# A change to a kernel

A Trainium2 kernel in Tile. Each change is traced through the code before it is run; then its result is given, and at the end why.

## The inputs

From the reference program:

~~~python
D_MODEL = 1024
BATCH = 1
SEQ = 512
DEPTH = 2
DEC_BATCH = 1
DEC_SEQ = 256
PAST_LEN = 128
N_META = 16
D_MIX = D_MODEL
A_WIDTH = 3 * D_MIX // 8
A_HEADS = 6
A_BLOCK = A_WIDTH // A_HEADS
CONV_WIDTH = 4
CONV_LEFT = 2
RG_C = 8.0
B_WIDTH = 3 * D_MIX // 8
B_HEADS = 6
B_HEAD_DIM = B_WIDTH // B_HEADS
HGRN_CHUNK = 64
C_WIDTH = D_MIX - A_WIDTH - B_WIDTH
C_GROUP = 16
C_GROUPS = C_WIDTH // C_GROUP
C_STATE = 64
D_FF = 4 * D_MODEL
EPS = 1e-6
IN_WIDTHS = (A_WIDTH, A_WIDTH, B_WIDTH, B_WIDTH, B_WIDTH, B_WIDTH, B_WIDTH, C_WIDTH)
D_IN = 2 * A_WIDTH + 5 * B_WIDTH + C_WIDTH
kernel_name = "hybrid_bidir_rglru_hgrn2_s5_encoder"
~~~

The reference program's inputs, by name, type and shape:

~~~text
x_prompt: float32 [1, 512, 1024]
x_sample: float32 [1, 256, 1024]
meta_tokens: float32 [16, 1024]
norm_mix: float32 [2, 1024]
w_in: float32 [2, 1024, 2944]
conv_w: float32 [2, 4, 384]
conv_b: float32 [2, 384]
rg_wr: float32 [2, 2, 6, 64, 64]
rg_br: float32 [2, 2, 384]
rg_wi: float32 [2, 2, 6, 64, 64]
rg_bi: float32 [2, 2, 384]
rg_lambda: float32 [2, 2, 384]
hgrn_lb_logits: float32 [2, 2, 384]
s5_a_re: float32 [2, 2, 16, 64]
s5_a_im: float32 [2, 2, 16, 64]
s5_log_dt: float32 [2, 2, 16]
s5_b_re: float32 [2, 2, 16, 64, 16]
s5_b_im: float32 [2, 2, 16, 64, 16]
s5_c_re: float32 [2, 2, 16, 16, 64]
s5_c_im: float32 [2, 2, 16, 16, 64]
s5_d: float32 [2, 256]
s5_glu_w: float32 [2, 256, 256]
s5_glu_b: float32 [2, 256]
mix_gain: float32 [2, 1024]
w_out: float32 [2, 1024, 1024]
norm_mlp: float32 [2, 1024]
w_up: float32 [2, 1024, 4096]
w_down: float32 [2, 4096, 1024]
norm_final: float32 [1024]
~~~

## The kernel

This version passes the check below. Parts that the changes do not touch are left out, as marked.

~~~python
import math
from contextlib import ExitStack, contextmanager
import numpy as np
import concourse.bass as bass
import concourse.tile as tile
from concourse import mybir
F32 = mybir.dt.float32
F32R = mybir.dt.float32r
BF16 = mybir.dt.bfloat16
I32 = mybir.dt.int32
AF = mybir.ActivationFunctionType
ALU = mybir.AluOpType
MULT, ADD, SUB = ALU.mult, ALU.add, ALU.subtract
D = 1024
KD = 8
META = 16
L = 2
DFF = 4096
DIN = 2944
EPS = 1e-6
NTB = 66
XA, GA, XQ, XI, XFF, XFB, XG, XU = 0, 384, 768, 1152, 1536, 1920, 2304, 2688
TWO_PI = 2 * math.pi
MAGIC = 12582912.0
C1 = 6.28125
C2 = float(np.float32(TWO_PI - C1))
C3 = float(TWO_PI - C1 - np.float64(np.float32(TWO_PI - C1)))
GELU_C = 0.044715
ORDER = "hi0 hc0 ri0 rc0 gh0 hf0 hi1 hc1 ri1 rc1 gh1 hf1 hi2 hc2 ri2 rc2 gh2 hf2 si0 sc0 si1 sc1 sf fA fB fC"
def ap(t, off, dims):
    a = t[:] if not isinstance(t, bass.AP) else t
    return bass.AP(a.tensor, a.offset + off, [list(a.ap[0])] + [list(d) for d in dims])
def flat(a):
    names = " ".join("abcdefg"[: len(a.shape) - 1])
    return a.rearrange(f"p {names} -> p ({names})") if len(a.shape) > 2 else a
class Shared:
    def __init__(self, ctx, tc, ins, outs):
        self.tc, self.nc = tc, tc.nc
        self.ins, self.outs = ins, outs
        pool = lambda n, **k: ctx.enter_context(tc.tile_pool(name=n, bufs=1, **k))
        self.cp = pool("c")
        self.dp = pool("dr", space=bass.MemoryType.DRAM)
        self.pp = pool("ps", space=bass.MemoryType.PSUM)
        self.banks = dict(mm=3, hb=3, rb=2)
        self.n = 0
        self.pc = {}
class Stream:
    def __init__(self, ctx, g, name, side, x, y, nx):
        self.g, self.name, self.side = g, name, side
        self.xin, self.yout, self.nx = x, y, nx
        self.T = META + 128 * nx
        self.NC, self.NCH = 2 * nx, self.T // 8
        self.CH = [META + 64 * k for k in range(self.NC)]
        self.halves = tuple((c, min(256 + META * (c == 0), self.T - c), c) for c in range(0, self.T, 256 + META)[: nx // 2]) if nx > 2 else ((0, self.T, 0),)
        self.halves_last = tuple((META + c, 256, c) for c in range(0, self.T - META, 256))
        self.wp = ctx.enter_context(self.tc.tile_pool(name=name + "_w", bufs=1))
        self.op = ctx.enter_context(self.tc.tile_pool(name=name + "_o", bufs=1))
        self.ready = {}
    def __getattr__(self, k):
        return getattr(self.g, k)
    @contextmanager
    def phase(self, name, tags, tmp, bank):
        with ExitStack() as st:
            self.gp = {t: st.enter_context(self.tc.tile_pool(name=f"{self.name}{name}_{t}", bufs=1, side=self.side, reuse_waits="tile")) for t in tags}
            self.tags, self.tmp, self.bank = tags, tmp, bank
            yield
    def _t(self, pool, shape, dt, tag, bufs):
        self.g.n += 1
        return pool.tile(list(shape), dt, tag=tag, name=f"{tag}_{self.g.n}", bufs=bufs)
    def c(self, shape, tag, dt=F32):
        return self._t(self.cp, shape, dt, tag, 1)
    def t(self, tag, shape=None, dt=F32):
        tag = tag or self.tmp
        shape = shape or (128, self.T)
        assert math.prod(shape[1:]) <= self.tags[tag][0], (tag, shape)
        return self._t(self.gp[tag], shape, dt, tag, self.tags[tag][1])
    def s(self, shape=None, dt=F32):
        return self.t(None, shape, dt)
    @contextmanager
    def using(self, tmp, bank):
        was = self.tmp, self.bank
        self.tmp, self.bank = tmp, bank
        yield
        self.tmp, self.bank = was
    def ps(self, tag=None):
        tag = tag or self.bank
        return self._t(self.pp, (128, 512), F32, tag, self.banks[tag])
    def dram(self, shape, tag):
        return self._t(self.dp, shape, F32, tag, 1)
    def buffers(self):
        self.pbd = self.c((128, self.NC, 2, 64), self.name + "pbd")
        self.nc.gpsimd.memset(flat(self.pbd[:]), 0.0)
        self.hdr = [self.dram((128, self.T), f"{self.name}h{k}") for k in range(KD)]
        self.ydr = [self.dram((128, self.T), f"{self.name}y{k}") for k in range(KD)]
    def setup(self):
        nc, g = self.nc, self.g
        ident = g.ident = self.c((128, 128), "ident")
        nc.vector.memset(ident[:], 1.0)
        nc.gpsimd.affine_select(out=ident[:], in_=ident[:], pattern=[[-1, 128]], compare_op=ALU.is_equal, fill=0.0, base=0, channel_multiplier=1)
        g.ones = self.c((128, 1), "ones")
        nc.vector.memset(self.ones[:], 1.0)
        g.bones = self.c((128, 128), "bones")
        nc.vector.memset(self.bones[:], 0.0)
        for h in range(2):
            nc.vector.memset(self.bones[h * 64 : h * 64 + 64, h * 64 : h * 64 + 64], 1.0)
        g.zb = self.c((1, 2), "zb", BF16)
        nc.vector.memset(self.zb[:], 0.0)
        g.consts = {}
        for n, v in (("eps", EPS), ("eps4", 4 * EPS), ("eps16", 16 * EPS), ("halfpi", math.pi / 2)):
            self.consts[n] = t = self.c((128, 1), "k_" + n)
            nc.vector.memset(t[:], v)
        a, b = self.s((128, 64), I32), self.s((128, 64), I32)
        nc.gpsimd.iota(a[:], pattern=[[0, 64]], base=0, channel_multiplier=1)
        nc.gpsimd.iota(b[:], pattern=[[1, 64]], base=0, channel_multiplier=0)
        nc.vector.tensor_scalar(out=a[:], in0=a[:], scalar1=63, scalar2=None, op0=ALU.bitwise_and)
        nc.vector.tensor_tensor(out=a[:], in0=a[:], in1=b[:], op=ALU.bitwise_xor)
        g.masks = {}
        for m in (1, 2, 4, 8, 16, 32):
            mk = self.c((128, 64), f"mk{m}", I32)
            nc.vector.tensor_scalar(out=b[:], in0=a[:], scalar1=2 * m - 0.5, scalar2=None, op0=ALU.is_lt)
            nc.vector.tensor_scalar(out=mk[:], in0=a[:], scalar1=m - 0.5, scalar2=None, op0=ALU.is_gt)
            nc.vector.tensor_tensor(out=mk[:], in0=mk[:], in1=b[:], op=MULT)
            self.masks[m] = mk
        g.eye2 = self.c((32, 16), "eye2")
        nc.vector.tensor_tensor(out=self.eye2[:], in0=ident[0:32, 0:16], in1=ident[0:32, 16:32], op=ADD)
        g.sdr = [
            dict(E=self.dram((4, 2, 128, 2, 2, 128), f"E{l}"), F=self.dram((4, 2, 128, 2, 2, 128), f"F{l}"), W=self.dram((8, 32, 240), f"W{l}"), TB=self.dram((8, 128, 2, 2, NTB), f"TB{l}"), r8=self.c((128, 16), f"r8{l}"))
            for l in range(L)
        ]
    def params(self):
        nc, g, ident = self.nc, self.g, self.ident
        I = self.ins
# ... lines 133 to 142 left out
        ps = self.ps()
# ... lines 144 to 151 left out
        ps = self.ps()
# ... lines 153 to 192 left out
        for n in ("rg_br", "rg_bi", "s5_glu_b"):
            a = self.pc[n]
            self.half[n] = t = self.c((128, a.shape[1]), "h_" + n)
            nc.vector.tensor_scalar(out=t[:], in0=a, scalar1=0.5, scalar2=None, op0=MULT)
    def gate_weights(self, l, i):
        gw = self.t("gw", (128, 2, 2, 128))
        self.nc.gpsimd.memset(flat(gw[:]), 0.0)
        for g, n in ((0, "rg_wr"), (1, "rg_wi")):
            for par in range(2):
                r = slice(par * 64, par * 64 + 64)
                self.nc.sync.dma_start(gw[r, :, g, r], self.ins[n][l, :, 2 * i + par].rearrange("d k j -> k d j"))
        return gw
    def columns(self, n, group, q=None):
        nc = self.nc
# ... lines 207 to 209 left out
        for name, pat in group:
            a = self.ins[name]
            a = a.rearrange("l d (gp g2) p -> (l d gp) (g2 p)", g2=2) if pat is None else a.rearrange(pat, p=128)
            (q or nc.sync).dma_start(r[off : off + a.shape[0], :], a)
            where[name] = (off, a.shape[0])
            off += a.shape[0]
        ps = self.ps()
        nc.tensor.transpose(ps[:, 0:off], r[0:off, :], self.ident[0:off, 0:off])
# ... lines 218 to 221 left out
    def load(self, first):
# ... lines 223 to 234 left out
        h = [self.t("h") for _ in range(KD)]
        self.x = [(self._t(self.op, (128, T), F32R, f"xh{k}", 1), self._t(self.op, (128, T), F32R, f"xl{k}", 1)) for k in range(KD)]
        stat = [self.ps("hb") for _ in self.halves]
        sq = self.c((128, 8), self.name + "sq")
        for b, (c0, w, _) in enumerate(self.halves):
# ... lines 240 to 248 left out
            for k in range(KD):
                ps = self.ps("mm")
# ... lines 251 to 255 left out
                gk = gain[:, k : k + 1]
                hi, lo = self.x[k]
                nc.scalar.activation(hi[:, sl], ps[:, 0:w], AF.Copy, scale=gk)
                nc.vector.scalar_tensor_tensor(out=lo[:, sl], in0=ps[:, 0:w], scalar=gk, in1=hi[:, sl].bitcast(F32), op0=MULT, op1=SUB)
                (nc.vector.tensor_copy, nc.scalar.copy)[k % 2](h[k][:, sl], ps[:, 0:w])
        if first:
            first.params()
        self.r1 = self._t(self.op, (128, T), F32, "r1", 1)
        self.rstd([(x[:, 0:w], c0, w) for x, (c0, w, _) in zip(stat, self.halves)], 1.0 / D, "eps", out=self.r1)
        for k in range(KD):
            nc.sync.dma_start(self.hdr[k][:], h[k][:])
    def final(self, m, t):
# ... lines 268 to 271 left out
                nc.sync.dma_start(self.gain[b][:], self.ins["norm_final"][b * 512 : b * 512 + 512].rearrange("(a f) -> a f", a=1).to_broadcast([128, 512]))
            self.done, self.early, self.sq = [], [], None
        self.done.append(t)
        was, self.sq = self.sq, self.s((128, n))
        nc.scalar.activation(self.sq[:], t[:], AF.Square)
        if 0 < m < KD - 1:
            nc.gpsimd.tensor_tensor(out=self.sq[:], in0=self.sq[:], in1=was[:], op=ADD)
        def turn(i, b):
            ps = self.ps("hb")
            for k in range(4):
                nc.tensor.transpose(ps[:, k * 128 : k * 128 + 128], self.done[4 * b + k][:, i * 128 : i * 128 + 128], self.ident[:])
            return ps
        def put(i, b, o):
            (nc.sync, nc.scalar)[b].dma_start(self.yout[0, i * 128 : i * 128 + 128, b * 512 : b * 512 + 512], o[:])
        if m == 3:
            for i in range(nt):
                o = self.t("t", (128, 512))
                nc.vector.tensor_tensor(out=o[:], in0=turn(i, 0)[:], in1=self.gain[0][:], op=MULT)
                self.early.append(o)
        if m == KD - 1:
            ps = self.ps("rb")
            for i in range(nt):
                for j, q in enumerate((was, self.sq)):
                    nc.tensor.matmul(ps[:, i : i + 1], q[:, i * 128 : i * 128 + 128], self.ones[:, 0:1], start=(j == 0), stop=(j == 1))
            st = self.t("t", (128, nt))
            nc.vector.tensor_scalar(out=st[:], in0=ps[:, 0:nt], scalar1=1.0 / D, scalar2=EPS, op0=MULT, op1=ADD)
            nc.vector.reciprocal(st[:], st[:])
            nc.scalar.activation(st[:], st[:], AF.Sqrt)
            for i in range(nt):
                r = st[:, i : i + 1]
                o = self.early[i]
                nc.scalar.activation(o[:], o[:], AF.Copy, scale=r)
                put(i, 0, o)
                o = self.t("t", (128, 512))
                nc.vector.scalar_tensor_tensor(out=o[:], in0=turn(i, 1)[:], scalar=r, in1=self.gain[1][:], op0=MULT, op1=MULT)
                put(i, 1, o)
    def split(self, k, y, gain, rs=None, n=None):
        nc, n = self.nc, n or self.T
        hi = self._t(self.op, (128, n), F32R, f"xh{k}", 1)
        lo = self._t(self.op, (128, n), F32R, f"xl{k}", 1)
        if rs is None:
            nc.scalar.activation(hi[:], y[:], AF.Copy, scale=gain)
            nc.vector.scalar_tensor_tensor(out=lo[:], in0=y[:], scalar=gain, in1=hi[:].bitcast(F32), op0=MULT, op1=SUB)
        else:
            nc.vector.scalar_tensor_tensor(out=y[:], in0=y[:], scalar=gain, in1=rs[:], op0=MULT, op1=MULT)
            nc.scalar.activation(hi[:], y[:], AF.Copy)
            nc.gpsimd.tensor_tensor(out=lo[:], in0=y[:], in1=hi[:].bitcast(F32), op=SUB)
        return hi, lo
    def sumsq(self, ys):
        nc = self.nc
        acc = None
        for y in ys:
            q = self.s()
            nc.scalar.activation(q[:], y[:], AF.Square)
            if acc is not None:
                nc.gpsimd.tensor_tensor(out=q[:], in0=q[:], in1=acc[:], op=ADD)
            acc = q
        return self.total(acc, self.halves)
    def total(self, acc, parts, w=None):
        out = []
        for c0, n, _ in parts:
            ps = self.ps()
            self.nc.tensor.matmul(ps[:, 0:n], ap(self.ones, 0, [[0, 128]]) if w is None else w[:], acc[:, c0 : c0 + n], start=True, stop=True)
            out.append((ps[:, 0:n], c0, n))
        return out
    def rstd(self, pss, scale, eps, out=None):
        r = out or self.s()
        for ps, c0, n in pss:
            self.nc.scalar.activation(r[:, c0 : c0 + n], ps, AF.Ln, scale=scale, bias=self.consts[eps][:])
        self.nc.scalar.activation(r[:], r[:], AF.Exp, scale=-0.5)
        return r
    def wsplit(self, raw):
        hi = self._t(self.wp, raw.shape, F32R, "wh", 2)
        lo = self._t(self.wp, raw.shape, F32R, "wl", 2)
        self.nc.scalar.activation(hi[:], raw, AF.Copy)
        self.nc.gpsimd.tensor_tensor(out=lo[:], in0=raw, in1=hi[:].bitcast(F32), op=SUB)
        return hi, lo
    def raw(self, shape):
        return self._t(self.wp, shape, F32, "wr", 3)
    def product(self, w, xs, halves, evac):
        nc = self.nc
        for b, (c0, n, o) in enumerate(halves):
            ps = self.ps("mm")
            last = len(xs) - 1
            for k, (xh, xl) in enumerate(xs):
                wh, wl = w[k]
                nc.tensor.matmul(ps[:, 0:n], wh, xh[:, c0 : c0 + n], start=(k == 0), stop=False)
                nc.tensor.matmul(ps[:, 0:n], wh, xl[:, c0 : c0 + n], start=False, stop=False)
                nc.tensor.matmul(ps[:, 0:n], wl, xh[:, c0 : c0 + n], start=False, stop=(k == last))
            evac(b, ps[:, 0:n])
    def fetch(self, name, l, c):
        key = name, l, c
        if key not in self.ready:
            raw = self.raw((128, KD, 128))
            self.nc.sync.dma_start(raw[:], self.ins[name][l].rearrange("(k p) f -> p k f", p=128)[:, :, c : c + 128])
            hi, lo = self.wsplit(raw[:])
            self.ready[key] = [(hi[:, k], lo[:, k]) for k in range(KD)]
        return self.ready[key]
    def project(self, l, cols, evacs):
        for c, ev in zip(cols, evacs):
            self.product(self.fetch("w_in", l, c), self.x, self.halves, ev)
    def scaled(self, out):
        def ev(b, ps):
            c0, n, _ = self.halves[b]
            sl = slice(c0, c0 + n)
            self.nc.vector.tensor_tensor(out=out[:, sl], in0=ps, in1=self.r1[:, sl], op=MULT)
        return ev
    def gelu(self, x):
        nc = self.nc
        u = self.s()
        nc.scalar.activation(u[:], x[:], AF.Square)
        nc.vector.scalar_tensor_tensor(out=u[:], in0=u[:], scalar=1.0 / GELU_C, in1=x[:], op0=ADD, op1=MULT)
        nc.scalar.activation(u[:], u[:], AF.Tanh, scale=math.sqrt(2.0 / math.pi) * GELU_C)
        nc.vector.scalar_tensor_tensor(out=x[:], in0=u[:], scalar=1.0, in1=x[:], op0=ADD, op1=MULT)
    def rglru_in(self, l, i):
        nc, T = self.nc, self.T
        xp = self.s((128, T + 3))
        for c0, n in ((0, 2), (T + 2, 1)):
            nc.gpsimd.memset(xp[:, c0 : c0 + n], 0.0)
        gw = self.gate_weights(l, i)
        def ev(b, ps):
            c0, n, _ = self.halves[b]
            nc.vector.tensor_tensor(out=xp[:, c0 + 2 : c0 + 2 + n], in0=ps, in1=self.r1[:, c0 : c0 + n], op=MULT)
        g = self.s()
        self.project(l, (XA + 128 * i, GA + 128 * i), (ev, self.scaled(g)))
        return xp, g, gw
    def rglru(self, l, i, xp, g, gw):
        nc, W = self.nc, self.T
        cw = lambda j: self.pc["conv_w"][:, (l * 4 + j) * 3 + i : (l * 4 + j) * 3 + i + 1]
        xc = self.s()
        nc.scalar.activation(xc[:], xp[:, 0:W], AF.Identity, scale=cw(0), bias=self.pc["conv_b"][:, l * 3 + i : l * 3 + i + 1])
        for j in range(1, 4):
            nc.vector.scalar_tensor_tensor(out=xc[:], in0=xp[:, j : j + W], scalar=cw(j), in1=xc[:], op0=MULT, op1=ADD)
        ts, aq = [], []
        for d in range(2):
            c = (l * 2 + d) * 3 + i
            col = lambda t: t[:, c : c + 1]
            t = [self.s((128, W)) for _ in range(2)]
            for gi, b in ((0, "rg_br"), (1, "rg_bi")):
                for c0, n, _ in self.halves:
                    ps = self.ps()
                    nc.tensor.matmul(ps[:, 0:n], gw[:, d, gi], xc[:, c0 : c0 + n], start=True, stop=True)
                    nc.scalar.activation(t[gi][:, c0 : c0 + n], ps[:, 0:n], AF.Tanh, scale=0.5, bias=col(self.half[b]))
            a, q = self.s((128, W)), self.s((128, W))
            nc.scalar.activation(a[:], t[0][:], AF.Exp, scale=col(self.sn4), bias=col(self.sn4))
            nc.scalar.activation(t[0][:], t[0][:], AF.Tanh, scale=col(self.sp4), bias=col(self.sp4))
            before = nc.scalar.activation(q[:], a[:], AF.Square)
            nc.vector.scalar_tensor_tensor(out=q[:], in0=q[:], scalar=1.0, in1=t[0][:], op0=ADD, op1=MULT)
            nc.vector.scalar_tensor_tensor(out=t[1][:], in0=t[1][:], scalar=1.0, in1=xc[:], op0=ADD, op1=MULT)
            ts.append(t)
            aq.append((a, q))
        self.gelu(g)
        hs = []
        for d in range(2):
            (a, q), t = aq[d], ts[d]
# ... lines 427 to 432 left out
            else:
                rev = lambda x: ap(x, W - 1, [[-1, W]])
                nc.vector.tensor_tensor_scan(out=rev(hh), data0=rev(a), data1=rev(q), initial=0.0, op0=MULT, op1=ADD)
            hs.append(hh)
        nc.gpsimd.tensor_tensor(out=hs[0][:], in0=hs[0][:], in1=hs[1][:], op=ADD)
        nc.vector.tensor_tensor(out=g[:], in0=g[:], in1=hs[0][:], op=MULT)
        return g
    def hgrn_in(self, l, i):
        nc, T = self.nc, self.T
        FP, K2, Q, V = self.t("hd", (128, 2, T)), self.t("hd", (128, 2, T)), self.s(), self.s()
        self.project(l, (XFF + 128 * i, XFB + 128 * i), [self.scaled(K2[:, d]) for d in range(2)])
        for d in range(2):
# ... lines 445 to 454 left out
    def to_tokens(self, src, dst, dstm):
        nc, w = self.nc, 128 * self.nx
        ps = self.ps()
        for k in range(self.nx):
            nc.tensor.transpose(ps[:, k * 128 : k * 128 + 128], src[:, META + 128 * k : META + 128 * k + 128], self.ident[:])
        pm, o = (ps, w) if w < 512 else (None, 0)
        if dstm is not None:
            pm = pm or self.ps()
            nc.tensor.transpose(pm[0:META, o : o + 128], src[:, 0:META], self.ident[:])
        nc.scalar.activation(flat(dst[:]), ps[:, 0:w], AF.Copy)
        if dstm is not None:
            nc.scalar.activation(dstm[:], pm[0:META, o : o + 128], AF.Copy)
# ... lines 467 to 484 left out
    def hgrn(self, l, FP, K2, Q, V):
        nc, tt, T, n = self.nc, self.nc.vector.tensor_tensor, self.T, self.NC
        VT, VTm = self.s((128, self.nx, 128)), self.t("hm", (META, 128))
        self.to_tokens(V, VT, VTm)
        K = self.s()
        tt(out=K[:], in0=K2[:, 0], in1=K2[:, 1], op=ADD)
        P, Pm = self.s((128, 128 * self.nx)), self.t("hn", (META, 2 * META))
        self.scores(K, Q, P, Pm, 0)
        QF = self.t("hd", (128, 2, T))
        tt(out=QF[:], in0=FP[:], in1=ap(Q, 0, [[0, 2], [1, T]]), op=MULT)
        for m in (1, 2, 4, 8, 16, 32):
# ... lines 496 to 505 left out
            self.scores(Km, Qm, P, Pm, m)
        tot = self.t("hn", (128, 2, n))
        nc.vector.tensor_copy(tot[:], ap(FP, META + 63, [[T, 2], [64, n]]))
        KT, KTm = [self.s((128, self.nx, 128)) for _ in range(2)], self.t("hm", (META, 128))
        for d in range(2):
            self.to_tokens(K2[:, d], KT[d], KTm if d == 0 else None)
        SB = self.t("hd", (128, 2, n, 64))
        for d in range(2):
            pss = [self.ps(), self.ps()]
            col = {}
            for k in range(n):
# ... lines 517 to 522 left out
                for h in range(2):
                    hs = slice(h * 64, h * 64 + 64)
                    nc.tensor.matmul(pss[par][hs, at : at + 64], kt[:, hs], vt[:, hs], start=True, stop=True)
            prev = None
            for k in range(n) if d == 0 else range(n - 1, -1, -1):
# ... lines 528 to 539 left out
        O = self.s()
        zero = lambda ps, w: nc.tensor.matmul(ps[:, 0:w], ap(self.zb, 0, [[0, 128]]), ap(self.zb, 0, [[0, w]]), start=True, stop=False, skip_group_check=True)
        mm = lambda out, w, x: nc.tensor.matmul(out, w, x, start=False, stop=False, skip_group_check=True)
        ps, mo = self.ps(), 64 * n
# ... lines 544 to 564 left out
        nc.scalar.activation(q[:], O[:], AF.Square)
        rs = self.rstd(self.total(q, self.halves, self.bones), 1.0 / 64, "eps")
        tt(out=O[:], in0=O[:], in1=rs[:], op=MULT)
        return O
    def hgrn_gate(self, l, i):
        nc = self.nc
        g, t = self.s(), self.s()
        self.project(l, [XG + 128 * i], [self.scaled(g)])
        nc.scalar.activation(t[:], g[:], AF.Tanh, scale=0.5)
        nc.vector.scalar_tensor_tensor(out=g[:], in0=t[:], scalar=1.0, in1=g[:], op0=ADD, op1=MULT)
        return g
    def s5_setup(self, l):
        nc, I, dr = self.nc, self.ins, self.sdr[l]
# ... lines 578 to 580 left out
        are, aim, dt = self.pc["s5_a_re"][:, ls], self.pc["s5_a_im"][:, ls], self.dt[:, ls]
        BRI = self.s((128, 2, 16, 16))
# ... lines 583 to 586 left out
        def sm(w):
            if pools[1] + w > 576:
                pools[:] = [self.s((128, 576)), 0]
            pools[1] += w
            return pools[0][:, pools[1] - w : pools[1]]
        def cmul(o, a, b, t, tt=tt):
            tt(out=t[0], in0=a[1], in1=b[1], op=MULT)
            tt(out=t[1], in0=a[0], in1=b[1], op=MULT)
            tt(out=o[1], in0=a[1], in1=b[0], op=MULT)
            tt(out=o[0], in0=a[0], in1=b[0], op=MULT)
            tt(out=o[0], in0=o[0], in1=t[0], op=SUB)
            tt(out=o[1], in0=o[1], in1=t[1], op=ADD)
# ... lines 599 to 614 left out
        PW = self.s((128, 2, 16, 9))
# ... lines 616 to 621 left out
        for _ in range(3):
# ... lines 623 to 640 left out
        ar1, be, den, t1 = sm(16), [sm(16), sm(16)], sm(16), sm(16)
# ... lines 642 to 673 left out
        CL = self.s((128, 4, 2, 64))
# ... lines 675 to 680 left out
        BD = [self.s((128, 2, 8, 32)) for _ in range(2)]
# ... lines 682 to 687 left out
        CT = self.s((128, 4, 128))
        ps = self.ps()
# ... lines 690 to 692 left out
        for qd in range(4):
            pt = self.ps()
            for d in range(2):
                g0 = 8 * d + 2 * qd
                pwr = lambda ri, n0, st, n: ap(PW, ri * 144 + g0 * 9 + n0, [[9, 2], [st, n], [0, 16]])
                EN, tE = self.s((128, 2, 2, 8, 16)), self.s((128, 2, 2, 8, 16))
                p = [pwr(i, 7 * d, 1 - 2 * d, 8) for i in range(2)]
                bb = [ap(BB, i * 256 + g0 * 16, [[16, 2], [0, 8], [1, 16]]) for i in range(2)]
                cmul([EN[:, i] for i in range(2)], bb, p, [tE[:, i] for i in range(2)])
                FN, tF = self.s((128, 2, 2, 9, 16)), [self.s((128, 2, 9, 16)) for _ in range(2)]
                p = [pwr(i, 8 * d, 1 - 2 * d, 9) for i in range(2)]
                ct = [ap(CT, (2 * d + i) * 128 + 2 * qd * 16, [[16, 2], [0, 9], [1, 16]]) for i in range(2)]
                cmul([FN[:, :, i] for i in range(2)], ct, p, [x[:] for x in tF], (nc.gpsimd if l == 0 else v).tensor_tensor)
                ps = self.ps()
                for g in range(2):
                    for ri in range(2):
                        nc.tensor.transpose(ps[:, (g * 2 + ri) * 128 : (g * 2 + ri) * 128 + 128], flat(EN[:, ri, g]), self.ident[:])
                ET = self.s((128, 2, 2, 128))
                for ri, sg in ((0, 1.0), (1, -1.0)):
                    nc.scalar.activation(ET[:, :, ri], ps[:].rearrange("p (g r f) -> p g r f", g=2, r=2)[:, :, ri], AF.Copy, scale=sg)
                nc.sync.dma_start(dr["E"][qd, d].rearrange("p g r f -> p (g r f)"), flat(ET[:]))
                nc.sync.dma_start(dr["F"][qd, d].rearrange("p g r f -> p (g r) f"), FN[:].rearrange("p g r a b -> p (g r) (a b)")[:, :, (1 - d) * 16 : (9 - d) * 16])
                for g in range(2):
                    for ri in range(2):
                        nc.tensor.matmul(pt[0:32, (g * 2 + d) * 128 : (g * 2 + d) * 128 + 128], BD[d][:, ri, 2 * qd + g], flat(FN[:, g, ri, d : d + 8]), start=(ri == 0), stop=(ri == 1))
            pv = pt[0:32].rearrange("p (g d m h) -> p g d m h", g=2, d=2, m=8)
            W, dg = self.s((32, 2, 15, 16)), self.s((32, 2, 16))
            nc.scalar.activation(W[:, :, 7:15], pv[:, :, 0], AF.Copy)
            nc.scalar.activation(W[:, :, 0:7], pv[:, :, 1, 0:7], AF.Copy)
            tt(out=W[:, :, 7], in0=W[:, :, 7], in1=pv[:, :, 1, 7], op=ADD)
            dc = self.dcol[:, l * 8 + 2 * qd : l * 8 + 2 * qd + 2]
            tt(out=dg[:], in0=self.eye2[:].unsqueeze(1).to_broadcast([32, 2, 16]), in1=dc.unsqueeze(2).to_broadcast([32, 2, 16]), op=MULT)
            tt(out=W[:, :, 7], in0=W[:, :, 7], in1=dg[:], op=ADD)
            nc.sync.dma_start(dr["W"][2 * qd : 2 * qd + 2].rearrange("g p x -> p g x"), W[:].rearrange("p g a b -> p g (a b)"))
    def s5_in(self, l, ft):
        x = self.s()
        self.project(l, [XU + 128 * ft], [self.scaled(x)])
        return x
    def s5(self, l, ft, XUt):
        nc, dr, N = self.nc, self.sdr[l], self.NCH
        tt = nc.vector.tensor_tensor
        ng = min(4, self.tags[self.tmp][0] // 128)
        X = [self.s((N, ng, 8, 16)) for _ in range(8 // ng)]
        for b in range(2):
            ps = self.ps()
            for j in range(4):
                nc.tensor.transpose(ps[0:N, j * 128 : j * 128 + 128], ap(XUt, 7 - b * 4 - j, [[8, N]]), self.ident[:])
            for q, x in enumerate(X):
                nc.scalar.activation(x[:, :, b * 4 : b * 4 + 4], ps[0:N].rearrange("p (j g h) -> p g j h", j=4, g=8)[:, ng * q : ng * q + ng], AF.Copy)
        ZT = [self.s((N, ng, 8, 16)) for _ in range(8 // ng)]
        for gq in range(4):
            gp = ft * 4 + gq
            UT, TB = self.s((128, 256)), self.s((128, 2, 2, NTB))
            TT = UT[:].rearrange("p (g f) -> p g f", g=2)
            U = self.t("su", (128, 2, N))
            if ng == 4:
                E, F = (self.s((128, 2, 2, 128)) for _ in range(2))
                e, f = ([x[:, d] for d in range(2)] for x in (E, F))
                nc.sync.dma_start(flat(E[:]).rearrange("p (d x) -> p d x", d=2), dr["E"][gp // 2, :, :, gp % 2].rearrange("d p r f -> p d (r f)"))
            else:
                e, f = ([self.s((128, 2, 128)) for _ in range(2)] for _ in range(2))
                for d in range(2):
                    nc.sync.dma_start(flat(e[d][:]), dr["E"][gp // 2, d, :, gp % 2].rearrange("p r f -> p (r f)"))
            ps = self.ps()
            for g2 in range(2):
                g = gq * 2 + g2
                nc.tensor.transpose(ps[:, g2 * N : g2 * N + N], flat(X[g // ng][:, g % ng]), self.ident[0:N, 0:N])
            nc.scalar.activation(flat(U[:]), ps[:, 0 : 2 * N], AF.Copy)
            nc.sync.dma_start(flat(TB[:]), flat(dr["TB"][gp]))
            if ng == 4:
                nc.sync.dma_start(flat(F[:]).rearrange("p (d x) -> p d x", d=2), dr["F"][gp // 2, :, :, gp % 2].rearrange("d p r f -> p d (r f)"))
            else:
                for d in range(2):
                    nc.sync.dma_start(flat(f[d][:]), dr["F"][gp // 2, d, :, gp % 2].rearrange("p r f -> p (r f)"))
            w = dr["W"][gp]
            for g2 in range(2):
                nc.sync.dma_start(TT[:, g2], bass.AP(w.tensor, w.offset + g2 * 16 * 240, [[16, 8], [240, 16], [1, 128]]))
            AB = [self.s((128, 2, 2, N)) for _ in range(2)]
            ps = self.ps()
            for d in range(2):
                for ri in range(2):
                    for g2 in range(2):
                        nc.tensor.matmul(ps[g2 * 64 : g2 * 64 + 64, (d * 2 + ri) * N : (d * 2 + ri) * N + N], e[d][:, ri, g2 * 64 : g2 * 64 + 64], U[:, g2], start=True, stop=True)
            o = lambda t, o, s1: ap(t, o, [[2 * N, 2], [s1, 2], [1, N]])
            tb = lambda i: ap(TB, i * 2 * NTB, [[NTB, 2], [0, 2], [1, N]])
            tt(out=o(AB[0], 0, N), in0=o(ps, 0, N), in1=tb(0), op=MULT)
            tt(out=o(AB[1], 0, N), in0=o(ps, N, -N), in1=tb(1), op=MULT)
            v = lambda t, o: ap(t, o, [[2 * N, 2], [1, N]])
            nc.gpsimd.tensor_tensor(out=v(AB[0], 0), in0=v(AB[0], 0), in1=v(AB[1], 0), op=ADD)
            nc.gpsimd.tensor_tensor(out=v(AB[0], N), in0=v(AB[0], N), in1=v(AB[1], N), op=SUB)
            GH = [self.s((128, 2, 2, N)) for _ in range(2)]
            for d in range(2):
                for ri in range(2):
                    x = (d * 2 + ri) * N
                    sc = lambda t: ap(t, x, [[1, N]]) if d == 0 else ap(t, x + N - 1, [[-1, N]])
                    nc.vector.tensor_tensor_scan(out=sc(GH[0]), data0=ap(dr["r8"], 8 * d + gp, [[0, N]]), data1=sc(AB[0]), initial=0.0, op0=MULT, op1=ADD)
            tt(out=o(AB[0], 0, N), in0=o(GH[0], 0, N), in1=tb(0), op=MULT)
            tt(out=o(AB[1], 0, N), in0=o(GH[0], N, -N), in1=tb(1), op=MULT)
            for d in range(2):
                for ri, op in ((0, SUB), (1, ADD)):
                    x = (d * 2 + ri) * N
                    sh = lambda t: ap(t, x + d, [[1, N - 1]])
                    nc.gpsimd.tensor_tensor(out=ap(GH[1], x + 1 - d, [[1, N - 1]]), in0=sh(AB[0]), in1=sh(AB[1]), op=op)
                nc.gpsimd.memset(ap(GH[1], d * 2 * N + (0, N - 1)[d], [[N, 2]]), 0.0)
            for g2 in range(2):
                ps = self.ps()
                r = slice(g2 * 64, g2 * 64 + 64)
                out = ps[0:N, 0:128]
                nc.tensor.matmul(out, U[:, g2], TT[:, g2], start=True, stop=False)
                for d in range(2):
                    for ri in range(2):
                        nc.tensor.matmul(out, GH[1][r, d, ri], f[d][r, ri], start=False, stop=(d == 1 and ri == 1))
                for b, zt in enumerate(ZT):
                    nc.scalar.activation(zt[:, :, gq * 2 + g2], ps[0:N, b * ng * 16 : b * ng * 16 + ng * 16].rearrange("p (j h) -> p j h", j=ng), AF.Copy)
        z = self.s()
        for b in range(2):
            ps = self.ps()
            for j in range(4):
                i = 4 * b + j
                nc.tensor.transpose(ps[:, j * N : j * N + N], flat(ZT[i // ng][:, i % ng]), self.ident[0:N, 0:N])
            nc.scalar.activation(ap(z, b * 4, [[1, 4], [8, N]]), ps[:, 0 : 4 * N].rearrange("p (j c) -> p j c", j=4), AF.Copy)
        self.gelu(z)
        return z
    def s5_glu(self, l, Z):
        nc = self.nc
        gw = [self.s((128, 256)) for _ in range(2)]
        for k in range(2):
            nc.sync.dma_start(gw[k][:], self.ins["s5_glu_w"][l, k * 128 : k * 128 + 128])
        ys = []
        for m in range(2):
            t = self.s()
            for c0, n, _ in self.halves:
                ps = self.ps()
                for k in range(2):
                    nc.tensor.matmul(ps[:, 0:n], gw[k][:, m * 128 : m * 128 + 128], Z[k][:, c0 : c0 + n], start=(k == 0), stop=(k == 1))
                nc.scalar.activation(t[:, c0 : c0 + n], ps[:, 0:n], AF.Tanh, scale=0.25, bias=self.half["s5_glu_b"][:, l * 2 + m : l * 2 + m + 1])
            ys.append(t)
        for t, z in zip(ys, Z):
            nc.vector.scalar_tensor_tensor(out=t[:], in0=t[:], scalar=1.0, in1=z[:], op0=ADD, op1=MULT)
        return ys
    def norm_in(self, l, h):
        gain = self.pc["norm_mix"]
        self.x = [self.split(k, h[k], gain[:, l * KD + k : l * KD + k + 1]) for k in range(KD)]
        self.fetch("w_in", l, XFF)
        pss = self.sumsq(h)
        self.r1 = self._t(self.op, (128, self.T), F32, "r1", 1)
        self.rstd(pss, 1.0 / D, "eps", out=self.r1)
        for k in range(KD):
            self.nc.sync.dma_start(self.hdr[k][:], h[k][:])
    def mix(self, l):
        nc = self.nc
        got = {}
        def finish(k0, nk):
            ys = []
            for k in range(k0, k0 + nk):
                ys.append(self.s())
                nc.sync.dma_start(ys[-1][:], self.ydr[k][:])
            r = self.rstd(self.sumsq(ys), 1.0 / (128 * nk), "eps4" if k0 == 3 else "eps16")
            for k, y in enumerate(ys, k0):
                self.x[k] = self.split(k, y, self.pc["mix_gain"][:, l * KD + k : l * KD + k + 1], r)
        keep = lambda k, y: nc.sync.dma_start(self.ydr[k][:], y[:])
        def step(op, i):
            if op == "hi":
                got["h", i] = self.hgrn_in(l, i)
            elif op == "hc":
# ... lines 858 to 875 left out
        for w in ORDER.split():
            tag = "hs" if w[0] == "h" or w in ("gh0", "gh1", "gh2", "fB") else "ss" if w[0] == "s" and "ss" in self.tags else "rs"
            with self.using(tag, "hb" if tag == "hs" else "rb"):
                if w[0] == "f":
                    finish(*dict(fA=(0, 3), fB=(3, 3), fC=(6, 2))[w])
                else:
                    step(w[:2], int(w[2:] or 0))
    def mix_out(self, l):
# ... lines 884 to 887 left out
        for m in range(KD):
            raw = self.raw((128, KD, 128))
            nc.sync.dma_start(raw[:], src[:, :, m * 128 : m * 128 + 128])
            hi, lo = self.wsplit(raw[:])
            t, res = self.t("h", (128, n)), self.s((128, n))
            nc.sync.dma_start(res[:], self.hdr[m][:, self.T - n : self.T])
            def ev(b, ps, t=t, res=res):
                c0, w, o = halves[b]
                nc.vector.tensor_tensor(out=t[:, o : o + w], in0=ps, in1=res[:, o : o + w], op=ADD)
            self.product([(hi[:, k], lo[:, k]) for k in range(KD)], self.x, halves, ev)
            new.append(t)
        return new
    def mlp(self, l, h):
        nc = self.nc
        n = h[0].shape[1]
        halves = self.halves if n == self.T else tuple((o, w, o) for _, w, o in self.halves_last)
        self.x = [self.split(k, h[k], self.pc["norm_mlp"][:, l * KD + k : l * KD + k + 1], n=n) for k in range(KD)]
        self.fetch("w_up", l, 0)
        down = self.ins["w_down"][l]
        NB = 8
        def ups(b):
            us = []
            for mp in range(2):
                for mi in range(2):
                    c0 = b * 512 + mp * 256 + mi * 128
                    w = self.fetch("w_up", l, c0)
                    t = self.s((128, n))
                    def ev(bb, ps, t=t):
                        sl = slice(halves[bb][0], halves[bb][0] + halves[bb][1])
                        nc.scalar.activation(t[:, sl], ps, AF.Relu)
                        nc.vector.tensor_tensor(out=t[:, sl], in0=t[:, sl], in1=ps, op=MULT)
                    self.product(w, self.x, halves, ev)
                    u = self.t("u", (128, 2, n), F32R)
                    nc.scalar.activation(u[:, 0], t[:], AF.Copy)
                    nc.gpsimd.tensor_tensor(out=u[:, 1], in0=t[:], in1=u[:, 0].bitcast(F32), op=SUB)
                    us.append((u[:, 0], u[:, 1]))
            return us
        def downs(b, us):
            for mq in range(2):
                for mp in range(2):
                    raw = self.raw((128, 4, 256))
                    c0 = mq * 512 + mp * 256
                    nc.sync.dma_start(raw[:], down[b * 512 : b * 512 + 512, c0 : c0 + 256].rearrange("(k p) f -> p k f", p=128))
                    hi, lo = self.wsplit(raw[:])
                    for mi in range(2):
                        m = mq * 4 + mp * 2 + mi
                        ms_ = slice(mi * 128, mi * 128 + 128)
                        def ev(bb, ps, t=h[m]):
                            sl = slice(halves[bb][0], halves[bb][0] + halves[bb][1])
                            nc.vector.tensor_tensor(out=t[:, sl], in0=ps, in1=t[:, sl], op=ADD)
                        self.product([(hi[:, k, ms_], lo[:, k, ms_]) for k in range(4)], us, halves, ev)
                        if b == NB - 1:
                            nc.vector.tensor_tensor(out=h[m][:], in0=h[m][:], in1=r2[:], op=MULT)
                            if l == L - 1:
                                self.final(m, h[m])
        us = ups(0)
        acc = self.s((128, n))
        nc.vector.tensor_tensor(out=acc[:], in0=h[0][:], in1=h[0][:], op=MULT)
        for t in h[1:]:
            q = self.s((128, n))
            nc.vector.tensor_tensor(out=q[:], in0=t[:], in1=t[:], op=MULT)
            nc.vector.tensor_tensor(out=acc[:], in0=acc[:], in1=q[:], op=ADD)
        pss = self.total(acc, halves)
        ms, r2 = self.s((128, n)), self._t(self.op, (128, n), F32, "r1", 1)
        for ps, c0, w in pss:
            nc.vector.tensor_scalar(out=ms[:, c0 : c0 + w], in0=ps, scalar1=1.0 / D, scalar2=EPS, op0=MULT, op1=ADD)
        for t in h:
            nc.vector.tensor_tensor(out=t[:], in0=t[:], in1=ms[:], op=MULT)
        nc.vector.reciprocal(r2[:], ms[:])
        for b in range(NB):
            nxt = ups(b + 1) if b + 1 < NB else None
            downs(b, us)
            us = nxt
        return h
    def mixers(self, l, **k):
        U = self.T + 3
        with self.phase(f"m{l}", {t: (dict(gw=512, hm=128, hn=32, su=2 * self.NCH, hd=2 * self.T).get(t, U), n) for t, n in k.items()}, "rs", "rb"):
            self.mix(l)
    def feed(self, l, **k):
        with self.phase(f"f{l}", {t: (dict(u=2 * self.T, t=512).get(t, self.T), n) for t, n in k.items()}, "m", "rb"):
            h = self.mlp(l, self.mix_out(l))
            if l + 1 < L:
                self.norm_in(l + 1, h)
MIX_A = dict(gw=2, hm=3, hn=4, su=2, hd=5, hs=9, rs=13)
MIX_B = dict(gw=2, hm=3, hn=4, su=2, hd=5, hs=9, rs=12, ss=18)
def trunk_kernel(tc, ins, outs):
    with ExitStack() as ctx:
        g = Shared(ctx, tc, ins, outs)
        a = Stream(ctx, g, "a", "left", ins["x_prompt"], outs[0], 4)
        b = Stream(ctx, g, "b", "right", ins["x_sample"], outs[1], 2)
        with a.phase("s0", dict(p=(10752, 1), t=(576, 11)), "t", "rb"):
            a.setup()
            a.buffers()
            b.buffers()
            with b.phase("i", dict(x=(D, 3), m=(D, 2), h=(b.T, 8)), "m", "rb"):
                b.load(a)
            a.s5_setup(0)
        b.mixers(0, **MIX_B)
        with a.phase("i", dict(x=(D, 5), m=(D, 1), h=(a.T, 8)), "m", "rb"):
            a.load(None)
        a.mixers(0, **MIX_A)
        b.feed(0, h=8, m=3, u=6)
        with a.phase("s1", dict(p=(10752, 1), t=(576, 11)), "t", "rb"):
            a.s5_setup(1)
        b.mixers(1, **MIX_B)
        a.feed(0, h=8, m=3, u=6)
        a.mixers(1, **MIX_A)
        b.feed(1, h=8, m=3, u=6, t=6)
        a.feed(1, h=8, m=3, u=6, t=9)
_INS = [
    "x_prompt", "x_sample", "meta_tokens", "norm_mix", "w_in", "conv_w", "conv_b", "rg_wr", "rg_br", "rg_wi", "rg_bi", "rg_lambda",
    "hgrn_lb_logits", "s5_a_re", "s5_a_im", "s5_log_dt", "s5_b_re", "s5_b_im", "s5_c_re", "s5_c_im", "s5_d", "s5_glu_w", "s5_glu_b",
    "mix_gain", "w_out", "norm_mlp", "w_up", "w_down", "norm_final",
]
_OUTS = [((1, 512, 1024), "float32"), ((1, 256, 1024), "float32")]
def kernel(**inputs):
    import concourse.bacc as _bacc
    import concourse.tile as _tile
    from concourse import mybir as _mybir
    from concourse.bass_utils import run_bass_kernel_spmd as _run
    nc = _bacc.Bacc("TRN2", target_bir_lowering=False, num_devices=1)
    arrays, ins, outs = {}, {}, []
    for name in _INS:
        a = np.ascontiguousarray(inputs[name])
        arrays[f"in_{name}_dram"] = a
        ins[name] = nc.dram_tensor(f"in_{name}_dram", a.shape, _mybir.dt.from_np(a.dtype), kind="ExternalInput").ap()
    for i, (shape, dtype) in enumerate(_OUTS):
        outs.append(nc.dram_tensor(f"out_{i}_dram", shape, _mybir.dt.from_np(np.dtype(dtype)), kind="ExternalOutput").ap())
    with _tile.TileContext(nc, schedule_with_timeline_sim=True) as tc:
        trunk_kernel(tc, ins, outs)
    r = _run(nc, [arrays], core_ids=[0])
    return tuple(r.results[0][f"out_{i}_dram"] for i in range(len(_OUTS)))
~~~

## The check

Each version is built for the chip and then run in the instruction-level simulator with its race detector on. The run must end, and the outputs must be finite and agree with the reference within bounds. A version can fail by a data race, a semaphore race, a deadlock, NaN or inf, wrong values, a read of memory that it has not written, or a refusal by the build. The simulator fills memory that was never written with NaN and refuses most reads of bytes that still belong to an earlier tile. Tile gives a tile its slot at its first write; tiles of one tag take their slots in the order in which the code first writes them, while other ready work may be reordered; a deadlock over slots is found when the kernel is built.

## Change 1, to the kernel above

~~~diff
--- before.py
+++ after.py
@@ -39,6 +39,7 @@
         self.ins, self.outs = ins, outs
         pool = lambda n, **k: ctx.enter_context(tc.tile_pool(name=n, bufs=1, **k))
         self.cp = pool("c")
+        self.wp = pool("w")
         self.dp = pool("dr", space=bass.MemoryType.DRAM)
         self.pp = pool("ps", space=bass.MemoryType.PSUM)
         self.banks = dict(mm=3, hb=3, rb=2)
@@ -53,7 +54,6 @@
         self.CH = [META + 64 * k for k in range(self.NC)]
         self.halves = tuple((c, min(256 + META * (c == 0), self.T - c), c) for c in range(0, self.T, 256 + META)[: nx // 2]) if nx > 2 else ((0, self.T, 0),)
         self.halves_last = tuple((META + c, 256, c) for c in range(0, self.T - META, 256))
-        self.wp = ctx.enter_context(self.tc.tile_pool(name=name + "_w", bufs=1))
         self.op = ctx.enter_context(self.tc.tile_pool(name=name + "_o", bufs=1))
         self.ready = {}
     def __getattr__(self, k):
@@ -341,13 +341,13 @@
         self.nc.scalar.activation(r[:], r[:], AF.Exp, scale=-0.5)
         return r
     def wsplit(self, raw):
-        hi = self._t(self.wp, raw.shape, F32R, "wh", 2)
-        lo = self._t(self.wp, raw.shape, F32R, "wl", 2)
+        hi = self._t(self.wp, raw.shape, F32R, "wh", 3)
+        lo = self._t(self.wp, raw.shape, F32R, "wl", 3)
         self.nc.scalar.activation(hi[:], raw, AF.Copy)
         self.nc.gpsimd.tensor_tensor(out=lo[:], in0=raw, in1=hi[:].bitcast(F32), op=SUB)
         return hi, lo
     def raw(self, shape):
-        return self._t(self.wp, shape, F32, "wr", 3)
+        return self._t(self.wp, shape, F32, "wr", 4)
     def product(self, w, xs, halves, evac):
         nc = self.nc
         for b, (c0, n, o) in enumerate(halves):
@@ -767,7 +767,8 @@
             w = dr["W"][gp]
             for g2 in range(2):
                 nc.sync.dma_start(TT[:, g2], bass.AP(w.tensor, w.offset + g2 * 16 * 240, [[16, 8], [240, 16], [1, 128]]))
-            AB = [self.s((128, 2, 2, N)) for _ in range(2)]
+            AB = self.s((128, 2, 2, 2, N))
+            AB = AB[:, 0], AB[:, 1]
             ps = self.ps()
             for d in range(2):
                 for ri in range(2):
@@ -780,7 +781,8 @@
             v = lambda t, o: ap(t, o, [[2 * N, 2], [1, N]])
             nc.gpsimd.tensor_tensor(out=v(AB[0], 0), in0=v(AB[0], 0), in1=v(AB[1], 0), op=ADD)
             nc.gpsimd.tensor_tensor(out=v(AB[0], N), in0=v(AB[0], N), in1=v(AB[1], N), op=SUB)
-            GH = [self.s((128, 2, 2, N)) for _ in range(2)]
+            GH = self.s((128, 2, 2, 2, N))
+            GH = GH[:, 0], GH[:, 1]
             for d in range(2):
                 for ri in range(2):
                     x = (d * 2 + ri) * N
@@ -969,7 +971,7 @@
             if l + 1 < L:
                 self.norm_in(l + 1, h)
 MIX_A = dict(gw=2, hm=3, hn=4, su=2, hd=5, hs=9, rs=13)
-MIX_B = dict(gw=2, hm=3, hn=4, su=2, hd=5, hs=9, rs=12, ss=18)
+MIX_B = dict(gw=2, hm=3, hn=4, su=2, hd=5, hs=9, rs=15)
 def trunk_kernel(tc, ins, outs):
     with ExitStack() as ctx:
         g = Shared(ctx, tc, ins, outs)
~~~

### Trace

1. The diff, hunk by hunk.
 - `Shared.__init__` gains `self.wp = pool("w")`, one SBUF pool opened after `c`.
 - `Stream.__init__` loses its own `wp` (pools `a_w` and `b_w`).
 - `wsplit` raises tags `wh` and `wl` from 2 to 3 buffers; `raw` raises `wr` from 3 to 4.
 - `s5`: `AB` becomes one tile (128,2,2,2,N) cut into `AB[:, 0], AB[:, 1]`.
 - `s5`: `GH` gets the same treatment.
 - `MIX_B` drops tag `ss` (18) and raises `rs` from 12 to 15.

2. Name resolution. `self.wp` is now read in `wsplit` and `raw` on a Stream that lacks it. `def __getattr__(self, k): return getattr(self.g, k)` finds it on Shared, where it is set before either Stream is built. The remaining uses pass it to `_t`, which only calls `pool.tile`. The name is sound.

3. Space. Each `wr`/`wh`/`wl` tile is 8*128 or 4*256 fp32 = 4096 B per partition. Before: (2+2+3)*4 KiB*2 streams = 56 KiB. After: (3+3+4)*4 KiB = 40 KiB, lower in every phase. In stream b's mixers, U = 272+3 = 275 elements = 1100 B; 18 tiles go and 3 come, about 16 KB less. No phase grows.

4. Can one stream's cached weights be overwritten by the other's allocations? `self.ready` is per stream, and holds tiles handed out earlier. The visible prefetches are `self.fetch("w_in", l, XFF)` in `norm_in` and `self.fetch("w_up", l, 0)` in `mlp`.
 - `w_up`: after the prefetch comes `us = ups(0)`, whose first fetch is key ("w_up", l, 0) itself. Nothing of `wp` is allocated between.
 - `b.feed(0)` ends in `norm_in(1, h)`, prefetching XFF for b. Next in code is `a.s5_setup(1)`, whose printed lines allocate only `self.s` tiles and PSUM, then `b.mixers(1)`. ORDER begins with `hi0`, and `hgrn_in` projects `XFF + 0` first.
 - `a.feed(0)` prefetches for a; `a.mixers(1)` is directly next.
 - `load` is partly left out. If it prefetches, b's load is followed by `a.s5_setup(0)` and `b.mixers(0)`, and a's load by `a.mixers(0)`, so no other-stream weights come between.
 So no printed prefetch has the other stream's fetches between it and its use.

5. Could the shared tags deadlock when two streams overlap? Take `b.mixers(1)` beside `a.feed(0)`. In code order all of b's `wh` tiles are first written before a's. Each `wh` tile's matmuls stand before the first write of the tile three later: `project` fetches, multiplies, then fetches again. In `downs`, one raw and one split serve two products, then the next raw is made. In `mix_out` it is one per m. `ups` also consumes each fetch immediately. The earliest unfinished instruction therefore always finds its slot held only by tiles whose readers are earlier in code. The sharing can delay a's weights, not block them for ever.

6. Sizes of the merged tiles. `t()` asserts `prod(shape[1:]) <= tags[tag][0]`. Stream a: N = 528/8 = 66, 8*66 = 528 <= 531. Stream b: N = 272/8 = 34, 8*34 = 272 <= 275. Both hold, by three elements.

7. Addressing. `ap(t, off, dims)` takes a slice as an AP, or applies `[:]`, and adds `off` to `a.offset`; `AB[1]` starts at element 4N. For b: `o(AB[1], 0, N)` covers 136 + {0,68} + {0,34} + 0..33, at most 271. `v(AB[0], N)` covers 34..67 and 102..135, inside the first half (0..135). The reversed scan `ap(t, x + N - 1, [[-1, N]])` for d=1, ri=1 has x = 102, running 135 down to 102. `GH[1][r, d, ri]` indexes a (128,2,2,N) view and gives (64, N), as the stationary operand was before. The partition step is still dim 0. No half reaches into the other.

8. Is every byte of `GH[1]` written before the matmul? For d=0, elements x+1..x+N-1 come from the GpSimd op and the memset writes offsets 0 and N. For d=1, x..x+N-2 and the memset at 2N+N-1 and 3N+N-1. The halves are all covered. Every input of these ops starts at partition 0, so the two-quadrant hazard that the Trainium skill's VectorE page describes does not arise; GpSimd touches only SBUF.

9. Do s-steps of stream b fit `rs` = 15? With "ss" absent, the tag expression chooses `rs`, as stream a does. `ng = min(4, 275 // 128)` = 2, so X has 4 tiles and ZT 4. Other shapes: UT 256, TB 2*2*66 = 264, e and f 256 each, `s5_glu` weights 256; all <= 275.
 - sc0, gq 0: X0..X3 (XUt is free after its transposes). First writes follow: e0, e1, TB, f0, f1, UT, AB, GH. X0 is free after both transposes, as g = 0,1 give g//2 = 0. Before AB: X1..X3 + 6 = 9 tiles. e is released after its matmuls. At the ZT writes: X1..X3, f0, f1, UT, GH, ZT0..3 = 11.
 - sc1, gq 1, with Z0 alive: Z0, X2, X3, ZT0..3 = 7, plus e0, e1, TB, f0, f1, UT = 13; then e leaves and AB, GH enter: 7 + TB, f0, f1, UT, AB, GH = 13.
 - sc1, gq 3: Z0, ZT 4, the six = 11.
 - End: ZT 4, Z0, z = 6, then gelu's u.
 - sf: 2 weights, Z 2, ys 2 = 6.
 The peak is 13 of 15.

10. What else lives in `rs` when the s-steps start? `keep` sends mixer results to `ydr` in DRAM; the lines of `step` are partly left out, so whether a rglru tile lingers cannot be seen. Stream a runs the same step code through one `rs` tag. Its old peak in sc1 at gq 1, with ng = 4, was Z0, X1 (plus X0 until g=3), ZT 2, F, UT, TB, AB 2, GH 2 = about 12 of 13, which leaves room for one lingering tile at most. Stream b has two spare. The count closes with margin.

11. Stream a's `rs` = 13 is unchanged and s5 needs two tiles fewer there. In b, the rglru steps have 15 where 12 sufficed.

12. Added waits: holding both halves in one slot only lengthens lifetimes, and readers of either half precede the next reuse. PSUM tags and banks are unaltered, and the `rb` bank was already used by s-steps.

13. Weighing: no step led to a fault. The riskiest new access is stream b's s5 drawing 13 live tiles from 15 `rs` slots, closed by X[g // ng] being released per gq and by e being read before AB is first written. Second is the XFF prefetch in the shared pool, closed by the order of calls in `trunk_kernel`. The forecast is that the kernel builds, runs and agrees with the reference; the remaining doubt lies in the unseen lines.

Verdict before the run: it passes the check (chance of passing: 90 in 100).

### Result

The version passed the check.

## Why change 1 passed

A near version deadlocked:

~~~text
DeadlockException: Deadlock detected!
Tile m_1340_7153 (needed by I-7154, InstDMACopy from kernel.py::893) is waiting for a slot of tag 'm' of pool 'bf0_m' (bufs=3); all of that tag's slots are held by m_1322_7048, m_1328_7083, m_1334_7118.
Tile gw_1096_5988 (needed by I-5989, InstMemset from kernel.py::199) is waiting for a slot of tag 'gw' of pool 'am0_gw' (bufs=2); all of that tag's slots are held by gw_864_4288, gw_980_5138.
[cut]
~~~

From that version to this one:

~~~diff
--- before.py
+++ after.py
@@ -768,5 +768,6 @@
             for g2 in range(2):
                 nc.sync.dma_start(TT[:, g2], bass.AP(w.tensor, w.offset + g2 * 16 * 240, [[16, 8], [240, 16], [1, 128]]))
-            AB = [self.s((128, 2, 2, N)) for _ in range(2)]
+            AB = self.s((128, 2, 2, 2, N))
+            AB = AB[:, 0], AB[:, 1]
             ps = self.ps()
             for d in range(2):
@@ -781,5 +782,6 @@
             nc.gpsimd.tensor_tensor(out=v(AB[0], 0), in0=v(AB[0], 0), in1=v(AB[1], 0), op=ADD)
             nc.gpsimd.tensor_tensor(out=v(AB[0], N), in0=v(AB[0], N), in1=v(AB[1], N), op=SUB)
-            GH = [self.s((128, 2, 2, N)) for _ in range(2)]
+            GH = self.s((128, 2, 2, 2, N))
+            GH = GH[:, 0], GH[:, 1]
             for d in range(2):
                 for ri in range(2):
@@ -970,5 +972,5 @@
                 self.norm_in(l + 1, h)
 MIX_A = dict(gw=2, hm=3, hn=4, su=2, hd=5, hs=9, rs=13)
-MIX_B = dict(gw=2, hm=3, hn=4, su=2, hd=5, hs=9, rs=12, ss=12)
+MIX_B = dict(gw=2, hm=3, hn=4, su=2, hd=5, hs=9, rs=15)
 def trunk_kernel(tc, ins, outs):
     with ExitStack() as ctx:
~~~

The riskiest spot is stream b's `s5`. With width 275, `ng` = 2, giving four X and four ZT tiles. In `sc1` at gq 1, Z0, X2, X3 and ZT0..3 make 7. UT, TB and `f[0]`, `f[1]` make 11, and the merged AB and GH make 13. `rs=15` holds that; where e0 and e1 are still held before AB, the count is also 13.

The near version gave this code `ss=12` with AB and GH as separate pairs. In `sc1` at gq 1, Z0, X2, X3, ZT0..3, UT, TB, `f[0]`, `f[1]` and AB[0] fill 12. AB[1] is the thirteenth, and its first write comes before the last readers of TB, AB, f and UT. None of those can leave: the second matmul that reads UT needs the `rb` PSUM slot that the source of AB[1] holds until AB[1] is written. The rule comes from the stated check: a tile takes its slot at first write, in code order within a tag.

The shown message names `bf0_m` and `am0_gw`, not `ss`; its rest is cut. Likely these are followers. Stream b's `mix_out` needs all of `self.x`, so its `res` tiles stay held. Stream a's gates use `rb` PSUM tiles that queue behind b's stalled s5, so its first `gw` tiles are not released. By the count, 15 with separate pairs would fit; not run.

On a chip. No chip run of this version is shown, and a pass in the simulator leaves that open.

The trace in hindsight. The forecast was right, and step 9 decided it with a peak of 13 against 15. Step 10 is false: "about 12 of 13, which leaves room for one lingering tile at most". X0 is released by gq 1's transposes, before AB is written, so the listed tiles are 11. UT can leave before GH[0] is written, and TB and GH[0] can leave before GH[1] is written, so the necessary peak is 9, leaving four. Step 11 is false for the peak: "s5 needs two tiles fewer there". Two fewer are allocated per gq, but the necessary peak falls from 9 to 8. Step 10 rested on the left-out part of `step`, and step 4 on that of `load`. The pass settles, for the simulator, that neither lingering tiles nor the shared weight pool blocked this build.

To carry over. When a kernel's tag is merged into another or its `bufs` lowered, count the live tiles at each first write in a middle trip too, where old inputs and new outputs are both held. The shown part of a cut deadlock message may name only tiles queued behind the starved tag.
